# A change to a kernel

A Trainium2 kernel in raw Bass. Each change is traced through the code before it is run; then its result is given, and at the end why.

## The inputs

From the reference program:

~~~python
D_MODEL = 1024
BATCH = 1
SEQ = 256
DEPTH = 2
N_CONV_LAYERS = DEPTH // 2
N_MLA_LAYERS = DEPTH - N_CONV_LAYERS
CONV_WIDTH = 3
V_HEAD_DIM = 128
N_HEADS = D_MODEL // V_HEAD_DIM
QK_NOPE_DIM = 128
QK_ROPE_DIM = 64
KV_LORA_RANK = D_MODEL // 4
Q_LORA_RANK = 3 * D_MODEL // 8
D_FF = -(-8 * D_MODEL // (3 * 256)) * 256
ROPE_THETA = 10000.0
RMS_EPS = 1e-6
Q_BLOCK = 128
DEPTH_2 = 1
EPS = 1e-6
GRID_W = 64
D_MIX = D_MODEL
GLA_HEADS = 4
GLA_DK = 64
GLA_DV = 128
GLA_KEY_WIDTH = GLA_HEADS * GLA_DK
GLA_WIDTH = GLA_HEADS * GLA_DV
GLA_GATE_RANK = 16
GLA_GATE_NORM = 16.0
GLA_CHUNK = 64
ATT_HEADS = 8
ATT_KV_HEADS = 2
ATT_HEAD_DIM = 64
ATT_WIDTH = ATT_HEADS * ATT_HEAD_DIM
ATT_KV_WIDTH = ATT_KV_HEADS * ATT_HEAD_DIM
N_GROUPS = 8
EXPERTS_PER_GROUP = 8
N_EXPERTS = N_GROUPS * EXPERTS_PER_GROUP
TOP_K = 2
D_EXPERT = 512
MOE_BLOCK = 128
D_IN = 2336
_drawn_inputs = setup_inputs
def setup_inputs(seed=0):
    out = dict(first_inputs(seed))
    for name, value in second_inputs(seed + 1).items():
        if name != "x":
            out[name + "_2"] = value
    return out
def setup_inputs(seed=0):
    import zlib
    import numpy as np
    out = dict(_drawn_inputs(seed))
    spreads = {}
    factors = {'conv_ffn_norm_g': 3.571,
     'kv_norm_g': 6.471,
     'kv_latent_norm_g': 5.748,
     'mla_norm_g': 8.0,
     'mla_q_norm_g': 8.0,
     'mla_ffn_norm_g': 3.34,
     'gla_up_fwd_bias_2': 3.766,
     'gla_up_bwd_bias_2': 4.036,
     'gla_out_gain_2': 4.461,
     'q_norm_gain_2': 3.543,
     'k_norm_gain_2': 4.444,
     'att_out_gain_2': 4.831,
     'norm2_gain_2': 2.947,
     'b_group_2': 8.0,
     'b_expert_2': 7.219,
     'final_gain_2': 2.826}
    for name, (base, spread) in spreads.items():
        noise = np.random.default_rng([zlib.crc32(name.encode()), seed]).standard_normal(out[name].shape)
        drawn = base * np.exp(spread * noise) if base else spread * noise
        out[name] = __import__('jax').numpy.asarray(drawn.astype(out[name].dtype))
    for name, factor in factors.items():
        out[name] = (out[name] * factor).astype(out[name].dtype)
    return out
~~~

## The kernel

This version passes the check below. Parts that the changes do not touch are left out, as marked.

~~~python
import concourse.bass as bass
from concourse import mybir
import numpy as np
F32 = mybir.dt.float32
F32R = mybir.dt.float32r
I32 = mybir.dt.int32
U32 = mybir.dt.uint32
ALU = mybir.AluOpType
ACT = mybir.ActivationFunctionType
AX = mybir.AxisListType.X
P = 128
T = 256
TT = T // P
D = 1024
# ... lines 15 to 29 left out
NE = NG * EPG
DE = 512
CAP = 32
QUAD = P // CAP
BIG_NEG = -3.0e38
UNIT = 2048
# ... lines 36 to 73 left out
        at, n = CONST[name]
# ... lines 75 to 86 left out
    for tt in range(TT):
# ... lines 88 to 90 left out
        at = CONST["ax_cos"][0] + 32 * tt
        c[:, at:at + 32] = np.cos(ang)
        at = CONST["ax_sin"][0] + 32 * tt
# ... lines 94 to 98 left out
def program(nc, a, consts_d, out):
    sems, chained = {}, {}
    def s(name):
        name = chained.get(name, name)
        if name not in sems:
            sems[name] = nc.alloc_semaphore(name)
        return sems[name]
# ... lines 106 to 133 left out
    def mark(name, n):
        sem, base = stages.get(name, (name, 0))
        return s(sem), base + n
# ... lines 137 to 145 left out
    late_consts, frow = (nc.alloc_sbuf_tensor_at(name, [P, D], F32, offset=behind + 4 * D * q) for q, name in enumerate(("late_consts", "frow")))
# ... lines 147 to 167 left out
    at = nc.lookup_mloc(x_slots).addr
    xS_hi, xS_lo, xT_hi, xT_lo = (nc.alloc_sbuf_tensor_at(name, [P, KD, T], F32R, offset=at + 4 * UNIT * q)
                                  for q, name in enumerate(("xS_hi", "xS_lo", "xT_hi", "xT_lo")))
    WORK = 14336
    work = sb("work", [P, WORK])
    h = sb("h", [P, TT, D])
    small = sb("small", [P, 248])
# ... lines 175 to 180 left out
    ps = nc.alloc_psum_tensor("ps", [P, 8, 512], F32)
# ... lines 182 to 185 left out
        at, n = CONST[name]
# ... lines 187 to 190 left out
    def wk(at, n):
        assert at + n <= WORK
        return work[:, at:at + n]
    def bank(b, n=512, at=0):
        return ps[:, b, at:at + n]
    def num(u, i=None):
        return u if i is None else i * RAW + u
    def load(sp, u, unit, i=None):
# ... lines 199 to 208 left out
    def pair_hi(act, q):
        u = U_WOUT + q
        act.wait_ge(s(f"raw_full{u % RAW}"), 16 * (u // RAW + 1))
        act.activation(pair_part(q, 0)[0], pair_part(q, 1)[1], ACT.Copy).then_inc(s("hi_done"), 1)
# ... lines 213 to 216 left out
    def split_hi(act, u, n, i=None):
# ... lines 218 to 221 left out
        act.activation(w_split[:, u % SPLIT, 0, 0:n], raw[:, u % RAW, 0:n], ACT.Copy).then_inc(s("hi_done"), 1)
# ... lines 223 to 228 left out
        at = slice(n * half, n * half + n)
        dve.wait_ge(s("hi_done"), u + 1)
        return dve.tensor_tensor(w_split[:, u % SPLIT, 1, at], raw[:, u % RAW, at], w_split[:, u % SPLIT, 0, at].bitcast(F32), ALU.subtract)
    def first_hi(act):
        half = UNIT // 2
        act.wait_ge(s("first_half"), 16)
        act.activation(w_split[:, 0, 0, 0:half], raw[:, 0, 0:half], ACT.Copy).then_inc(s("first_hi"), 1)
        act.wait_ge(s("raw_full0"), 16)
        act.activation(w_split[:, 0, 0, half:UNIT], raw[:, 0, half:UNIT], ACT.Copy).then_inc(s("hi_done"), 1)
    def first_lo(dve):
        half = UNIT // 2
# ... lines 240 to 275 left out
    def by_token(pe, u, outs, x, chunks, k, c, n, first, last_unit, cols=None, i=None, between=None, ready=None, tiles=range(TT)):
        unit_ready(pe, u, i)
        hi, lo = weights(u, k, c)
        for tt in tiles:
# ... lines 280 to 297 left out
        for tt in range(TT):
# ... lines 299 to 342 left out
    SQ = (2048, 8448)
    def square(act, tag, q, tt):
# ... lines 345 to 348 left out
        act.activation(wk(SQ[tag == "n2"], D), x, ACT.Square, accum_out=small[:, tt:tt + 1]).then_inc(s("all_ssq"), 1)
    def norm_act(act, tag, after):
        for tt in range(TT):
# ... lines 352 to 355 left out
        pool.tensor_tensor(small[:, 4 + tt:5 + tt], small[:, 2 + tt:3 + tt], const("half")[:, 0:1], ALU.pow).then_inc(s("all_rstd"), 1)
    def norm_pool(pool, tag):
        for tt in range(TT):
# ... lines 359 to 366 left out
        for tt in range(TT):
# ... lines 368 to 370 left out
        for tt in range(TT):
# ... lines 372 to 376 left out
    def turn_rows(pe, prev, tag, tt, ks):
        pe.wait_ge(*mark(f"{prev}_h", 1 if tt == 0 else 2 + ks[0] // 4))
# ... lines 379 to 385 left out
        for ks in (range(4), range(4, KD)):
# ... lines 387 to 407 left out
    def both_rstd_pool(pool, tag, at=4):
        pool.wait_ge(*mark(f"{tag}_mean", 1))
        pool.tensor_tensor(small[:, at:at + 2], small[:, 2:4], const("half")[:, 0:1].broadcast_to([P, 2]), ALU.pow).then_inc(s("all_rstd"), 1)
# ... lines 411 to 413 left out
        for tt in range(TT):
# ... lines 415 to 418 left out
        for tt in range(TT):
# ... lines 420 to 426 left out
    def operand_act(act, tag, psum_tag, banks, gain, dst, first=0, at=0, also=None):
# ... lines 428 to 435 left out
    def operand_dve(dve, tag, banks, gain, dst, first=0):
# ... lines 437 to 445 left out
    FIRST_ROWS = [("conv_norm", "conv_norm_g"), ("conv_w", "conv_w")]
# ... lines 447 to 453 left out
    def parameter_columns(pe, part, b):
# ... lines 455 to 459 left out
        pe.transpose(bank(b, n), work[0:n, ROW_AT + P * part:ROW_AT + P * part + P], ident[0:n, 0:n]).then_inc(s("pcol_T"), 1)
# ... lines 461 to 463 left out
    CONV_ORDER = (1, 2, 0)
# ... lines 465 to 494 left out
        last = by_token(pe, u, ACC, (aT_hi[:, j % 2], aT_lo[:, j % 2]), [0, 1], 2, D, 512, False, j == JC - 1,
                        between=first_rows(pe, "cv", "ffn1") if j == JC - 1 else None)
        last.then_inc(s("used"), 1)
    def conv_act(act):
# ... lines 499 to 504 left out
        for j in range(JC):
# ... lines 506 to 515 left out
            act.activation(wk(CV, 512), bank(conv_bank(j, 0)), ACT.Copy).then_inc(s("cv_c"), 1)
# ... lines 517 to 586 left out
    def ffn_pe(pe, n, base):
        t = f"ffn{n}"
        prev, after = (("cv", "mla"), ("mla", "n1"))[n - 1]
# ... lines 590 to 598 left out
        def down(u, slot_j, jj, i=None, last_block=False):
            pe.wait_ge(s(f"{t}_alo"), jj)
            last = by_token(pe, u, ACC, (aT_hi[:, slot_j], aT_lo[:, slot_j]), [0, 1], 2, D, 512, False, last_block, i=i,
                            between=first_rows(pe, t, after) if last_block else None)
            last.then_inc(s("used"), 1)
# ... lines 604 to 680 left out
        for first, count, width in groups:
# ... lines 682 to 698 left out
    def rope_tables_dve(dve):
# ... lines 700 to 704 left out
        for tt in range(TT):
# ... lines 706 to 716 left out
        dve.tensor_scalar(ang, ang, -1.0, float(np.pi / 2), ALU.mult, ALU.add).then_inc(s("angles"), 1)
# ... lines 718 to 836 left out
        for tt in range(TT):
# ... lines 838 to 845 left out
        for half in range(2):
# ... lines 847 to 869 left out
    def mla_act(act):
# ... lines 871 to 876 left out
        def latent_squares(units, b, n, at):
# ... lines 878 to 881 left out
            last.then_inc(s("all_ssq"), 1)
# ... lines 883 to 891 left out
        def queries_read(done, first, heads, b):
            act.wait_ge(*done)
            act.activation(wk(QN + T * first, T * heads), ps[:, b:b + heads // 2, :].rearrange("p b n -> p (b n)"), ACT.Copy).then_inc(s("qn_read"), 1)
        def keys_read(q, b):
            act.wait_ge(s("keys"), q + 1)
            act.activation(wk(KN + 1024 * q, 1024), ps[:, b:b + 2, :].rearrange("p b n -> p (b n)"), ACT.Copy).then_inc(s("kn_read"), 1)
        def rotated_read(half):
            act.wait_ge(s("qpe_T"), half + 1)
            act.activation(wk(QPT + 512 * half, 512), bank(half), ACT.Copy).then_inc(s("qpt"), 1)
        def head(t):
# ... lines 902 to 910 left out
            if 1 <= t <= HEADS:
# ... lines 912 to 915 left out
                act.activation(wk(PT + 384 * (v % 2), 384), bank(2, 384), ACT.Copy).then_inc(s("pt_read"), 1)
            if t >= 2:
                v = t - 2
                act.wait_ge(s("att"), v + 1)
                act.activation(xT_hi[:, v, :], bank(3, T, T * (v % 2)), ACT.Copy).then_inc(s("at_hi"), 1)
# ... lines 921 to 924 left out
        act.activation(wk(KPT, T), bank(3, T), ACT.Copy).then_inc(s("kpt"), 1)
# ... lines 926 to 928 left out
        for half in range(2):
# ... lines 930 to 947 left out
    def mla_dve(dve):
# ... lines 949 to 957 left out
        for tt in range(TT):
# ... lines 959 to 966 left out
        for tt in range(TT):
# ... lines 968 to 972 left out
        for tt in range(TT):
# ... lines 974 to 977 left out
        def rotate(b):
# ... lines 979 to 981 left out
            dve.sem_inc(s("qpe"), 1)
# ... lines 983 to 1038 left out
    def end1_dve(dve):
# ... lines 1040 to 1044 left out
        for tt in range(TT):
            dve.tensor_tensor(h[:, tt, :], h[:, tt, :], wk(GROW, D), ALU.mult).then_inc(s("gained"), 1)
# ... lines 1047 to 1051 left out
        for tt in range(TT):
# ... lines 1053 to 1056 left out
    def end1_act(act):
# ... lines 1058 to 1061 left out
        for tt in range(TT):
            act.wait_ge(s("gained"), tt + 1)
            act.activation(wk(D * tt, D), h[:, tt, :], ACT.Square, accum_out=small[:, 6 + tt:7 + tt]).then_inc(s("all_ssq"), 1)
# ... lines 1065 to 1067 left out
        pool.tensor_tensor(small[:, 24:26], small[:, 22:24], const("half")[:, 0:1].broadcast_to([P, 2]), ALU.pow).then_inc(s("all_rstd"), 1)
# ... lines 1069 to 1117 left out
        for tt in range(TT):
# ... lines 1119 to 1122 left out
    def gla_scores_pe(pe):
        pe.wait_ge(*mark("qe_ke", 1))
        pe.wait_ge(*mark("sg_read", 1))
        for d in range(2):
            for n in range(NCH):
                for r in range(2):
                    for par in range(2):
                        rows = slice(64 * par, 64 * par + 64)
# ... lines 1131 to 1144 left out
    def gla_kv_pe(pe):
        pe.wait_ge(*mark("klt", 1))
        for odd in (1, 0):
            if not odd:
                pe.wait_ge(*mark("masked", 1))
            for d, n in ((d, n) for d in range(2) for n in range(NCH) if n % 2 == odd and n != (NCH - 1, 0)[d]):
                rows = slice(64 * (n % 2), 64 * (n % 2) + 64)
# ... lines 1152 to 1162 left out
        for tt in range(TT):
# ... lines 1164 to 1168 left out
    def gla_past_pe(pe):
        for n in range(NCH):
            half = slice(64 * (n % 2), 64 * (n % 2) + 64)
            for r in range(2):
                for par in range(2):
                    rows = slice(64 * par, 64 * par + 64)
# ... lines 1175 to 1183 left out
        for tt in range(TT):
# ... lines 1185 to 1191 left out
    def win_act(act):
# ... lines 1193 to 1197 left out
        for tt in range(TT):
            for r in range(2):
                dst = wk(QK + 640 * tt, 512).rearrange("p (i r c) -> p i r c", r=2, c=AD)[:, :, r, :]
                act.activation(dst, bank(4 + tt, 256, 256 * r).rearrange("p (i c) -> p i c", c=AD), ACT.Copy, scale=row_scale(tt))
            act.activation(wk(QK + 640 * tt + 512, P), bank(7, P, 256 * tt), ACT.Copy, scale=row_scale(tt))
            last = act.activation(wk(AV + P * tt, P), bank(7, P, 256 * tt + P), ACT.Copy, scale=row_scale(tt))
# ... lines 1204 to 1213 left out
        act_step(act, act.activation(blk(5), blk(3), ACT.Exp, scale=-1.0))
# ... lines 1215 to 1218 left out
        for tt in range(TT):
            last = act.activation(wk(SG + 512 * tt, 512), bank(6 + tt), ACT.Silu, scale=row_scale(tt))
# ... lines 1221 to 1223 left out
        act.activation(xw(QT, 1024), ps[:, 0:2, :].rearrange("p b n -> p (b n)"), ACT.Copy)
        act.wait_ge(*mark("akT", 1))
        act.activation(wk(KT, T), bank(2, T), ACT.Copy).then_inc(s("akt"), 1)
        act.wait_ge(*mark("d1d3", 1))
        act.activation(blk(4), blk(2), ACT.Exp).then_inc(s("e"), 1)
        act.activation(blk(6), blk(2), ACT.Exp, scale=-1.0).then_inc(s("e"), 1)
# ... lines 1230 to 1233 left out
        for tt in range(TT):
            last = act.activation(wk(GV + 512 * tt, 512), bank(4 + tt), ACT.Copy, scale=row_scale(tt))
# ... lines 1236 to 1238 left out
    def qk_squares_dve(dve):
        parts = [(A[5], 0, 1024), (A[6], 1024, 256)]
        dve.wait_ge(*mark("qk_read", 1))
        for at, first, n in parts:
            last = dve.tensor_tensor(wk(at, n), wk(QK + first, n), wk(QK + first, n), ALU.mult)
        last.then_inc(s("qk_squared"), 1)
        dve.wait_ge(s("qk_squared"), 1)
        for at, first, n in parts:
            last = dve.tensor_reduce(small[:, 88 + first // AD:88 + (first + n) // AD],
# ... lines 1248 to 1272 left out
        for tt in range(TT):
# ... lines 1274 to 1278 left out
        for tt in range(TT):
# ... lines 1280 to 1286 left out
    def win_dve(dve):
# ... lines 1288 to 1296 left out
        dve.tensor_tensor(work[0:16, ZT:ZT + 512].rearrange("p (z t) -> p z t", z=2), ps[0:16, 6, :].rearrange("p (z t) -> p z t", z=2),
# ... lines 1298 to 1305 left out
        dve.tensor_tensor(wk(GQ, 1024).rearrange("p (q t) -> p q t", q=4), ps[:, 2:4, :].rearrange("p b (q t) -> p (b q) t", q=2),
# ... lines 1307 to 1349 left out
    def gla_masked_dve(dve):
        dve.wait_ge(s("mask_room"), 1)
        dve.wait_ge(*mark("gscores", 1))
        for d in range(2):
            for half in range(2):
                rows = slice(64 * half, 64 * half + 64)
                at = CONST["keep_b" if d else "keep_f"][0]
                mask = cst[rows, at:at + 64].bitcast(U32)[:, None, :].broadcast_to([64, 4, 64])
                for par in range(2):
                    dst = work[rows, A[(3, 7)[d]]:A[(3, 7)[d]] + 1024].rearrange("p (g c) -> p g c", c=2 * P)[:, :, par * P + 64 * half:par * P + 64 * half + 64]
                    src = ps[rows, 6 + par, 256 * d:256 * d + 256].rearrange("p (g c) -> p g c", c=64)
                    last = dve.copy_predicated(dst, mask, src)
        last.then_inc(s("masked"), 1)
    def gla_states_dve(dve):
# ... lines 1364 to 1367 left out
        for q in range(3):
            for d in range(2):
                n = q + 1 if d == 0 else 2 - q
                m = n - 1 if d == 0 else n + 1
                for r in range(2):
# ... lines 1373 to 1375 left out
                    else:
                        prev = wk(A[(5, 8)[d]] + 256 * (m - 1 if d == 0 else m) + DV * r, DV)
                        at = A[2] + 512 * d + T * r + CH * m + LAST[d]
                        last = dve.scalar_tensor_tensor(dst, prev, work[:, at:at + 1], added(d, m, r), ALU.mult, ALU.add)
# ... lines 1380 to 1385 left out
        for tt in range(TT):
# ... lines 1387 to 1397 left out
    def gqa_pe(pe):
        def scores(t):
            c, par = slot(t)
            rows = slice(64 * par, 64 * par + 64)
            for tt in range(TT):
                last = pe.matmul(bank(t % 2, T, T * tt), xw(QT, 1024)[rows, T * c + P * tt:T * c + P * tt + P],
                                 work[rows, KT:KT + T], start=True, stop=True, skip_group_check=True)
# ... lines 1405 to 1412 left out
        def weighted(v):
# ... lines 1414 to 1416 left out
            for tt in range(TT):
                for kk in range(TT):
                    last = pe.matmul(bank(O_BANK, AD, T * tt + AD * (v % 4)), xw(PT2 + 512 * (v % 2) + T * kk + P * tt, P),
                                     wk(AV + P * kk + AD * (v // 4), AD), start=kk == 0, stop=kk == 1, skip_group_check=True)
# ... lines 1421 to 1424 left out
        def part_out(q, tt, part):
            unit_ready(pe, U_WOUT + q)
            hi, lo = weights(U_WOUT + q, 2, D)
            cs = slice(512 * part, 512 * part + 512)
            for i, ch in enumerate((2 * q, 2 * q + 1)):
                last = passes(pe, ACC[tt][part], oT[0][:, ch, tt * P:(tt + 1) * P], oT[1][:, ch, tt * P:(tt + 1) * P],
# ... lines 1431 to 1477 left out
        for tt in range(TT):
# ... lines 1479 to 1481 left out
    def gqa_act(act):
        for t in range(AH + 1):
            if t < AH:
# ... lines 1485 to 1488 left out
                for tt in range(TT):
                    last = act.activation(xw(PB2 + 512 * (t % 2) + T * tt, T), bank(t % 2, T, T * tt), ACT.Exp,
                                          bias=small[:, m + tt:m + tt + 1], scale=AD ** -0.5,
                                          accum_out=small[:, m + 2 + tt:m + 3 + tt])
                last.then_inc(s("aexps"), 1)
            if t == 4:
                act.wait_ge(*mark("past", 1))
                act.activation(blk(0), ps[:, 6:8, :].rearrange("p b n -> p (b n)"), ACT.Copy).then_inc(s("past_read"), 1)
            if t >= 1:
# ... lines 1498 to 1501 left out
                act.activation(xw(PT2 + 512 * (v % 2), 512), bank(P_BANK), ACT.Copy).then_inc(s("apt_read"), 1)
            if t >= 7:
                pair_hi(act, t - 6)
            if t == 1:
                act.wait_ge(*mark("kl_T", 1))
                act.activation(blk(6), ps[:, 4:6, :].rearrange("p b n -> p (b n)"), ACT.Copy).then_inc(s("klt"), 1)
            if t == 4:
                for tt in range(TT):
                    act.wait_ge(*mark("osum", tt + 1))
                    for q in range(4 * tt, 4 * tt + 4):
                        last = act.activation(wk(A[2] + P * q, P), wk(OSUM + P * q, P), ACT.Square, accum_out=small[:, 64 + q:65 + q])
                    last.then_inc(s("all_ssq"), 1)
# ... lines 1514 to 1516 left out
        for tt in range(TT):
            last = act.activation(wk(A[2] + 512 * tt, 512), xw(OA + 512 * tt, 512), ACT.Square, accum_out=small[:, 164 + tt:165 + tt])
        last.then_inc(s("all_ssq"), 1)
        operand_act(act, "mo", "on_T", [(ON_BANK, 2), (ON_BANK + 1, 2)], lambda k: col("att_out", k), oT, first=4)
    def gqa_dve(dve):
# ... lines 1522 to 1565 left out
        for tt in range(TT):
            last = dve.tensor_scalar(xw(ON + 512 * tt, 512), xw(OA + 512 * tt, 512), small[:, 168 + tt:169 + tt], None, ALU.mult)
        last.then_inc(s("on"), 1)
        operand_dve(dve, "mo", [(ON_BANK, 2), (ON_BANK + 1, 2)], lambda k: col("att_out", k), oT, first=4)
# ... lines 1570 to 1574 left out
    GU, SI, AT, YS, ST = 8448, 8704, 8832, 9088, 9600
    N2 = 0
    BLK = D // QUAD
    xstat = wk(XSTAT, 1024).rearrange("p (k m) -> p k m", m=P)
    astat = [wk(AT + 128 * b, 128).rearrange("p (c j m) -> p c j m", c=2, m=CAP) for b in range(2)]
    RANK_BANK, COUNT_BANK = (0, 2), 2
    N2_SUM, N2_MEAN = 4, 6
    def residual(pe, parts):
        for j in parts:
            for tt in range(TT):
                pe.matmul(bank(4 + j, BLK, BLK * tt), ident, h[:, tt, BLK * j:BLK * j + BLK], start=tt == 0, stop=True, skip_group_check=True)
    def first_gather(pe, tt):
        pe.wait_ge(s(("sel_first", "sel")[tt]), 1)
        for half, b in enumerate((3, 1)):
            for k in range(4 * half, 4 * half + 4):
                last = pe.matmul(bank(b, P, (k % 4) * P), h[:, tt, P * k:P * k + P], sel[:, tt, :],
                                 start=tt == k % 4 == 0, stop=tt == 1, skip_group_check=True)
            if tt:
                last.then_inc(s(("x_first", "x_second")[half]), 1)
    def router_pe(pe):
        def logits(tt):
            for k in range(KD):
# ... lines 1597 to 1600 left out
                last = pe.matmul(bank(4 + tt, NG + NE), wk(XT2 + T * k + P * tt, P), wr[:, k, :], start=k == 0, stop=k == KD - 1,
                                 skip_group_check=True)
# ... lines 1603 to 1612 left out
        pe.matmul(bank(RANK_BANK[0], NE), const("before"), a0, start=True, stop=True, skip_group_check=True).then_inc(s("ranks"), 1)
        pe.matmul(bank(RANK_BANK[1], NE), const("ones"), a0, start=True, stop=False, skip_group_check=True)
# ... lines 1615 to 1618 left out
        pe.matmul(bank(RANK_BANK[1], NE), const("before"), a1, start=False, stop=True, skip_group_check=True).then_inc(s("ranks"), 1)
        residual(pe, (0,))
    def x_half(act, quad):
        act.wait_ge(s("x_first"), quad + 1)
        for k in range(4):
            last = act.activation(xstat[:, k, :], bank(3, P, P * k), ACT.Copy, scale=col("norm2", k))
        last.then_inc(s("xa"), 1)
    def router_act(act):
        def squares(tt):
# ... lines 1628 to 1630 left out
            act.activation(wk(SQ[1], D), h[:, tt, :], ACT.Square, accum_out=tiny[:, N2_SUM + tt:N2_SUM + tt + 1]).then_inc(s("all_ssq"), 1)
        def turned(tt, b):
            act.wait_ge(*mark("n2_T", 4 * tt + b + 1))
            for q in range(2):
                last = act.activation(wk(XT2 + 512 * b + T * q + P * tt, P), bank(b, P, T * q + P * tt), ACT.Copy, scale=col("norm2", 2 * b + q))
# ... lines 1636 to 1644 left out
        for tt in range(TT):
            m = 40 * tt
            act.wait_ge(s("gmax"), tt + 1)
            act.activation(wk(TMP + 16 * tt, NG), wk(LG + 72 * tt, NG), ACT.Exp, bias=small[:, m + 8:m + 9],
                           accum_out=small[:, m + 9:m + 10]).then_inc(s("gsum"), 1)
        for tt in range(TT):
# ... lines 1651 to 1653 left out
    def router_dve(dve):
        def add_part(q):
# ... lines 1656 to 1660 left out
            src = ps[:, 4 + 2 * tt + at // 512:4 + 2 * tt + (at + n) // 512, :].rearrange("p b n -> p (b n)")
# ... lines 1662 to 1667 left out
        def mean(tt):
            dve.wait_ge(*mark("n2_ssq", tt + 1))
            dve.tensor_scalar(tiny[:, N2_MEAN + tt:N2_MEAN + tt + 1], tiny[:, N2_SUM + tt:N2_SUM + tt + 1], 1.0 / D, EPS, ALU.mult, ALU.add)\
                .then_inc(s("all_mean"), 1)
# ... lines 1672 to 1675 left out
        mean(0)
        add_part(2)
        turned(1, 1)
        mean(1)
# ... lines 1680 to 1710 left out
        def first_select(tt):
# ... lines 1712 to 1714 left out
            dve.tensor_tensor(sel[:, tt, :].rearrange("p (j m) -> p j m", j=QUAD), iota[:, None, 1:CAP + 1].broadcast_to([P, QUAD, CAP]),
                              wk(RANK + NE * tt, QUAD)[:, :, None].broadcast_to([P, QUAD, CAP]), ALU.is_equal)\
# ... lines 1717 to 1725 left out
    def by_tile(at, n=1):
        return small[:, 0:80].rearrange("p (t c) -> p t c", c=40)[:, :, at:at + n]
    def choices_dve(dve):
# ... lines 1729 to 1735 left out
        for tt in range(TT):
            last = dve.tensor_scalar(wk(GATE + NE * tt, NE), wk(ONE + 128 * tt, NE), by_tile(36)[:, tt, :], None, ALU.mult)
        dve_step(dve, last)
        for tt in range(TT):
# ... lines 1740 to 1744 left out
        more = T // CAP - 1
        for q in range(more):
            last = dve.tensor_scalar(small[:, 131 + q:132 + q], small[:, 130:131], float(CAP * (q + 1)), None, ALU.is_gt)
# ... lines 1748 to 1752 left out
    def round_count(eng):
        return eng.value_load(rounds_i[0:1, 0:1], min_val=1, max_val=T // CAP)
# ... lines 1755 to 1760 left out
    QUADS = NE // QUAD
# ... lines 1762 to 1767 left out
    RING_FROM, IN_RING = 3 * FIRST_STEP - 1, 6
    assert LOOPS * LOOP + FIRST_STEP == NE - 2 and LOOP == QUAD
# ... lines 1770 to 1778 left out
    def expert_loop(eng, r, step):
        with eng.Fori(0, LOOPS) as i:
            for q in range(FIRST_STEP, FIRST_STEP + LOOP):
                step(i * LOOP + q, r * NE + i * LOOP + q, r * QUADS + i * (LOOP // QUAD) + q // QUAD, q, True, (r, i))
    def one_step(step, r, e, more):
        i = LOOPS if e >= FIRST_STEP else 0
        step(e, r * NE + e, r * QUADS + e // QUAD, e - i * LOOP, more, (r, i))
    def slot_of(d):
# ... lines 1787 to 1792 left out
        if k in (2, 9):
            return wk(0 if k == 2 else OUT_AT, 2 * UNIT).rearrange("p (u n) -> p u n", u=2)
        if k in (3, 4):
            at = X_SLOT + (0 if k == 4 else 2 * UNIT)
            return x_slots[:, at:at + 2 * UNIT].rearrange("p (u n) -> p u n", u=2)
        at = RAW + 2 * ((U_WOUT + 1 + k - 6) % SPLIT)
        return ring[:, at:at + 2, :]
    APART_LOADS = 3
    def apart_chunk(k):
        at = (wk(XT2, D), wk(XT2 + D, D), frow[:, :], late_consts[:, :])[k]
# ... lines 1803 to 1814 left out
    def moe_sp(sp):
# ... lines 1816 to 1826 left out
        def whole(d, at):
            sp.dma_start(slot_of(d), a["moe_units"][bass.ds(at, 1)].rearrange("a p (u n) -> p (a u) n", u=2)).then_inc(landed(d), 16)
        def apart(r):
            def chunk(dst, k, n):
                sp.dma_start(dst, a["moe_units"][APART, :, D * k:D * (k + n)]).then_inc(landed(APART), 16)
# ... lines 1832 to 1839 left out
            chunk(frow[:, :], 2, 1)
        def refill(r, d):
            sp.wait_ge(s("moe_read"), r * DOUBLES + last_in(d) + 1)
            whole(d, d)
        def one_round(r):
            if not isinstance(r, int):
                sp.wait_ge(s("combined"), r + 1)
# ... lines 1847 to 1860 left out
            sp.wait_ge(s("moe_read"), r * DOUBLES + (APART + 1))
            sp.dma_start(frow[:, :], a["final_gain_2"][None, :].broadcast_to([P, D])).then_inc(s("rows_loaded"), 16)
            first = RING_FROM + IN_RING
            with sp.Fori(0, (DOUBLES - 1 - first) // IN_RING) as i:
                for k in range(IN_RING):
                    sp.wait_ge(s("moe_read"), r * DOUBLES + i * IN_RING + (last_in(first + k) + 1))
                    whole(first + k, i * IN_RING + (first + k))
            sp.wait_ge(s("moe_read"), r * DOUBLES + last_in(DOUBLES - 1) + 1)
            for half, sem in ((0, landed(DOUBLES - 1)), (1, s("moe_last"))):
                sp.dma_start(slot_of(DOUBLES - 1)[:, half, :], a["moe_units"][DOUBLES - 1, :, UNIT * half:UNIT * half + UNIT]).then_inc(sem, 16)
            if isinstance(r, int):
# ... lines 1872 to 1879 stand in the diff
        def up_like(at, d, b, lane, half):
            if d == APART:
                pe.wait_ge(landed(d), at[0] * (16 * APART_LOADS) + 16 * APART_LOADS)
                w = [apart_chunk(k) for k in range(4)]
            else:
                w = double(at, d).rearrange("p u (k s c) -> p (u k) s c", k=2, s=2)
                w = [w[:, k] for k in range(4)]
            for k in range(4):
                for j in range(QUAD):
                    last = pe.matmul(ps[CAP * j:CAP * j + CAP, b, 0:BLK], xstat[:, 4 * half + k, CAP * lane:CAP * lane + CAP],
# ... lines 1890 to 1904 stand in the diff
            for k in range(4 * half, 4 * half + 4):
                for tt in range(TT):
                    last = pe.matmul(bank(b, P, (k % 4) * P), h[:, tt, P * k:P * k + P], sel[:, tt, :],
                                     start=tt == 0, stop=tt == 1, skip_group_check=True)
            last.then_inc(s(("x_first", "x_second")[half]), 1)
        def turn(E, par, b):
            pe.wait_ge(s("gu_read"), E + 1)
            pe.wait_ge(s("tsel"), E + 1)
            for c in range(2):
                pe.transpose(bank(b, P, P * c), wk(GU + P * c, P), ident)
# ... lines 1915 to 1929 stand in the diff
                pe.wait_ge(s("xa"), quad + 1)
            up_like(at, d, par, lane, 0)
            pe.wait_ge(s("y_out"), E)
            turn(E - 1, 1 - par, T_BANK)
            if q >= 2:
                combine(par)
# ... lines 1936 to 1943 left out
            down(at, d + 2, T_BANK, 1 - par)
        def one_round(r):
            g, quad = r * NE, r * QUADS
            if isinstance(r, int):
                first_gather(pe, 1)
                for tt in range(TT):
                    last = pe.matmul(bank(COUNT_BANK, NE), const("ones"), wk(AA + NE * tt, NE), start=tt == 0, stop=tt == 1, skip_group_check=True)
# ... lines 1951 to 1971 left out
            up_like(at, d, 1, QUAD - 1, 0)
            pe.wait_ge(s("y_out"), g + (NE - 1))
            turn(g + (NE - 2), 0, T_BANK)
            combine(1)
            up_like(at, d + 1, 1, QUAD - 1, 1)
            pe.wait_ge(s("a_mul"), g + (NE - 1))
# ... lines 1978 to 1991 stand in the diff
        act.activation(tiny[:, 2:3], cst[:, 0:1], ACT.Silu)
        act.sem_inc(s("y_out"), 1)
        def gu_out(at, d, par):
            act.wait_ge(s("moe_read"), doubles_before(at, d + 2))
            act.activation(wk(GU, BLK), bank(par, BLK), ACT.Copy).then_inc(s("gu_read"), 1)
        def turned(E, par, b):
            act.wait_ge(s("gu_T"), E + 1)
            act.activation(wk(ST + 256 * par, 256), bank(b, 256, 256), ACT.Copy)
            act.activation(wk(SI, 128).rearrange("p (c j m) -> p c j m", c=2, j=2),
                           bank(b, 256).rearrange("p (c s j m) -> p c s j m", c=2, s=2, j=2)[:, :, 0, :, :], ACT.Silu).then_inc(s("si"), 1)
        def y_out(at, d, par, b):
            act.wait_ge(s("moe_read"), doubles_before(at, d + 1))
            act.activation(wk(YS + BLK * par, BLK), bank(b, BLK), ACT.Copy).then_inc(s("y_out"), 1)
        def step(e, E, quad, q, more, at):
            d, par, lane = 3 * q - 1, q % 2, q % QUAD
# ... lines 2007 to 2010 left out
            y_out(at, d + 2, 1 - par, T_BANK)
        def one_round(r):
# ... lines 2013 to 2021 left out
                act.wait_ge(s("rounds"), 1)
                n = round_count(act)
            one_step(step, r, NE - 2, False)
            at, q = (r, LOOPS), NE - 1 - LOOPS * LOOP
            d = 3 * q - 1
            turned(g + (NE - 2), 0, T_BANK)
# ... lines 2028 to 2042 stand in the diff
        gain2 = pcol[:, ROWS["norm2"] + 4:ROWS["norm2"] + 8]
        def column(at, e, tt, n=1):
            if isinstance(e, int):
                return wk(at + NE * tt + e, n)
            return work[:, bass.ds(e + (at + NE * tt), n)]
        def select(e, quad):
            for tt in range(TT):
                chosen = dve.tensor_tensor(sel[:, tt, :].rearrange("p (j m) -> p j m", j=QUAD),
                                           const("iota")[:, None, 1:CAP + 1].broadcast_to([P, QUAD, CAP]),
                                           column(RANK, e, tt, QUAD)[:, :, None].broadcast_to([P, QUAD, CAP]), ALU.is_equal)
# ... lines 2053 to 2057 left out
        def places(e, par):
            for tt in range(TT):
                last = dve.tensor_scalar(wk(TSEL + 256 * par + P * tt, P).rearrange("p (j m) -> p j m", j=QUAD),
                                         const("iota")[:, None, 1:CAP + 1].broadcast_to([P, QUAD, CAP]), column(RANK, e, tt), column(GATE, e, tt),
# ... lines 2062 to 2067 left out
        def a_mul(E, par, b):
            dve.wait_ge(s("si"), E + 1)
            dve.tensor_tensor(astat[par], bank(b, 256).rearrange("p (c s j m) -> p c s j m", c=2, s=2, j=2)[:, :, 1, :, :],
                              wk(SI, 128).rearrange("p (c j m) -> p c j m", c=2, j=2), ALU.mult).then_inc(s("a_mul"), 1)
        def step(e, E, quad, q, more, at):
            par, lane = q % 2, q % QUAD
# ... lines 2074 to 2079 left out
        def one_round(r):
# ... lines 2081 to 2092 left out
                dve.wait_ge(s("rounds"), 1)
                n = round_count(dve)
            one_step(step, r, NE - 2, False)
            a_mul(g + (NE - 2), 0, T_BANK)
            places(NE - 1, 1)
            a_mul(g + (NE - 1), 1, X_BANK)
            dve.tensor_scalar(wk(RANK, 2 * NE), wk(RANK, 2 * NE), -float(CAP), None, ALU.add).then_inc(s("next_ranks"), 1)
# ... lines 2100 to 2147 stand in the diff
        def load_rows(eng, names):
            for name, src in names:
                v = a[src]
                v = v.rearrange({1: "(k p) -> k p", 2: "a (k p) -> (a k) p", 3: "a b (k p) -> (a b k) p"}[len(v.shape)], p=P)
                first = names is FIRST_ROWS
                row = ROWS[name] - (0 if first else N_FIRST)
                at = ROW_AT + (0 if first else P)
                eng.dma_start(work[row:row + v.shape[0], at:at + P], v).then_inc(s("first_params" if first else "params"), 16)
        @block.sync
        def _(sp):
            for tt in range(TT):
                sp.dma_start(h[:, tt, :], a["x"][0, P * tt:P * tt + P, :]).then_inc(s(f"h_loaded{tt}"), 16)
            first, half = conv_unit(CONV_ORDER[0], 0)[0], UNIT // 2
            sp.dma_start(raw[:, 0, 0:half], first[:, 0:half]).then_inc(s("first_half"), 16)
            sp.dma_start(raw[:, 0, half:UNIT], first[:, half:UNIT]).then_inc(s("raw_full0"), 16)
# ... lines 2163 to 2170 left out
            for base, n, units, first in ((U_FFN1, 1, mla_units, U_MLA), (U_FFN2, 2, win_units, U_WIN)):
# ... lines 2172 to 2175 left out
                        j = i * 2 + (1 + q)
                        load(sp, base + 2 + 3 * q, ffn_unit(n, 0, j), i)
                        load(sp, base + 3 + 3 * q, ffn_unit(n, 1, j), i)
                        load(sp, base + 4 + 3 * q, ffn_unit(n, 2, i * 2 + q), i)
                load(sp, base + N_FFN - 1, ffn_unit(n, 2, JF - 1))
                for q, unit in enumerate(units):
                    load(sp, first + q, unit)
            for q in range(2):
                load_pair(sp, q, wout_units[q])
# ... lines 2185 to 2190 stand in the diff
        def _(pool):
            pool.memset(zeros[:, :].bitcast(F32), 0.0).then_inc(s("zeros"), 1)
            pool.wait_ge(s("ident_loaded"), 16)
            norm_pool(pool, "cv")
            pool.wait_ge(s("consts_loaded"), 16)
            load_rows(pool, OTHER_ROWS)
            with nc.allow_non_contiguous_dma(reason="256 words"):
                pool.dma_start(pos_i[:, :], a["positions"][0].rearrange("(t p) -> p t", p=P)).then_inc(s("params"), 16)
# ... lines 2199 to 2222 left out
                pool.tensor_tensor(tiny[:, N2 + tt:N2 + tt + 1], tiny[:, N2_MEAN + tt:N2_MEAN + tt + 1], const("half")[:, 0:1], ALU.pow)\
# ... lines 2224 to 2260 left out
def columns(w, starts, width):
    return np.stack([w[:, c:c + width].reshape(-1, P, width).transpose(1, 0, 2).reshape(P, -1) for c in starts])
def rows(w, starts, height):
    return np.stack([w[r:r + height].reshape(-1, P, w.shape[1]).transpose(1, 0, 2).reshape(P, -1) for r in starts])
def in_turn(*units):
    return np.stack(units, axis=1).reshape(-1, P, units[0].shape[2])
def packed_weights(v):
# ... lines 2268 to 2270 left out
    out["conv_units"] = in_turn(*(columns(w, [kind * D + c for c in every(D, 256)], 256) for kind in range(3)),
                                rows(v["conv_w_out"][0], every(D, 256), 256))
    for n, name in ((1, "conv_ffn"), (2, "mla_ffn")):
        w = v[name + "_w13"][0]
        out[f"ffn{n}_units"] = in_turn(*(columns(w, [kind * DFF + c for c in every(DFF, 256)], 256) for kind in range(2)),
                                       rows(v[name + "_w2"][0], every(DFF, 256), 256))
    out["dq_units"] = rows(v["mla_w_dq"][0], every(D, 512), 512)
    out["dkv_units"] = rows(v["w_dkv"], every(D, 512), 512)
    heads = v["mla_w_uq"][0].reshape(QR, HEADS, NOPE + ROPE)
    plain, turned = heads[:, :, 0:NOPE].reshape(QR, HEADS * NOPE), heads[:, :, NOPE:].reshape(QR, HEADS * ROPE)
# ... lines 2281 to 2284 left out
    out["wo_units"] = rows(v["mla_w_o"][0], every(D, 256), 256)
    w = v["w_in_2"][0]
    out["win_gate_units"] = columns(w, [1536], 160)
    halves_of = lambda at: rows(w[:, at:at + 512], every(D, 512), 512)
    out["win_units"] = np.concatenate([columns(w, [2080], 256), halves_of(1568), columns(w, [0, 256], 256), halves_of(1024), halves_of(512)])
    out["wout_units"] = rows(v["w_out_2"][0], every(D, 256), 256)
    up = np.stack([v[name][0].reshape(NE, 4, 2, P, DE).transpose(0, 1, 3, 2, 4) for name in ("w_gate_2", "w_up_2")], axis=4)
    up = up.reshape(NE, 2, 2, P, UNIT).transpose(0, 1, 3, 2, 4).reshape(NE, 2, P, 2 * UNIT)
    down = v["w_down_2"][0].reshape(NE, 4, P, D).transpose(0, 2, 1, 3).reshape(NE, P, 2 * UNIT)
# ... lines 2294 to 2300 stand in the diff
_INS = ["x", "positions", "conv_norm_g", "conv_w_in", "conv_w", "conv_w_out", "conv_ffn_norm_g", "conv_ffn_w13",
        "conv_ffn_w2", "kv_norm_g", "w_dkv", "kv_latent_norm_g", "w_ukv", "mla_norm_g", "mla_w_dq", "mla_q_norm_g",
        "mla_w_uq", "mla_w_o", "mla_ffn_norm_g", "mla_ffn_w13", "mla_ffn_w2", "final_norm_g", "norm1_gain_2",
        "w_in_2", "gla_up_fwd_2", "gla_up_fwd_bias_2", "gla_up_bwd_2", "gla_up_bwd_bias_2", "gla_out_gain_2",
        "q_norm_gain_2", "k_norm_gain_2", "att_out_gain_2", "w_out_2", "norm2_gain_2", "w_group_2", "b_group_2",
        "w_expert_2", "b_expert_2", "w_gate_2", "w_up_2", "w_down_2", "final_gain_2"]
def kernel(**inputs):
# ... lines 2308 to 2311 left out
    given = {name: np.asarray(inputs[name]) for name in _INS}
    units = packed_weights(given)
    for name, v in [(n, v) for n, v in given.items() if n not in PACKED] + list(units.items()):
        v = np.ascontiguousarray(v)
# ... lines 2316 to 2323 left out
~~~

## The check

Each version is built for the chip and then run in the instruction-level simulator with its race detector on. The run must end, and the outputs must be finite and agree with the reference within bounds. A version can fail by a data race, a semaphore race, a deadlock, NaN or inf, wrong values, a read of memory that it has not written, or a refusal by the build. The simulator fills memory that was never written with NaN and refuses most reads of bytes that still belong to an earlier tile.

## Change 1, to the kernel above

~~~diff
--- before.py
+++ after.py
@@ -1872,8 +1872,10 @@
                 sp.wait_ge(s("rounds"), 1)
                 return round_count(sp)
         rounds(sp, one_round)
+    HALF = D // 2
     def moe_pe(pe):
         pe.sem_inc(s("combined"), 1)
+        pe.sem_inc(s("half_combined"), 1)
         def double(at, d):
             pe.wait_ge(landed(d), turn_of(at, d) * 16)
             return slot_of(d)
@@ -1890,15 +1892,20 @@
                                      w[k][:, j // 2, BLK * (j % 2):BLK * (j % 2) + BLK], start=half == k == 0, stop=half == 1 and k == 3,
                                      skip_group_check=True)
             last.then_inc(s("moe_read"), 1)
-        def down_part(w, ks, b, par):
-            for k in ks:
+        def down(at, d, b, par):
+            w = double(at, d).rearrange("p u (k c) -> p (u k) c", k=2)
+            for k in range(4):
                 for j in range(QUAD):
                     last = pe.matmul(ps[CAP * j:CAP * j + CAP, b, 0:BLK], astat[par][:, k % 2, k // 2, :], w[:, k, BLK * j:BLK * j + BLK],
                                      start=k == 0, stop=k == 3, skip_group_check=True)
+            last.then_inc(s("moe_read"), 1)
+        def last_down(w, half):
+            for k in range(4):
+                for j in range(2):
+                    rows = slice(CAP * (2 * half + j), CAP * (2 * half + j) + CAP)
+                    last = pe.matmul(ps[rows, 0, 0:BLK], astat[1][:, k % 2, k // 2, :], w[:, half, HALF * k + BLK * j:HALF * k + BLK * j + BLK],
+                                     start=k == 0, stop=k == 3, skip_group_check=True)
             return last
-        def down(at, d, b, par):
-            w = double(at, d).rearrange("p u (k c) -> p (u k) c", k=2)
-            down_part(w, range(4), b, par).then_inc(s("moe_read"), 1)
         def gather(quad, half, b):
             if half == 0:
                 pe.wait_ge(s("sel"), quad + 1)
@@ -1915,15 +1922,14 @@
             for tt in range(TT):
                 last = pe.transpose(bank(b, P, 2 * P + P * tt), wk(TSEL + 256 * par + P * tt, P), ident)
             last.then_inc(s("gu_T"), 1)
-        def combine(par, final=False):
+        def combine(par, blocks=range(QUAD)):
             for tt in range(TT):
-                for j in range(QUAD):
+                for j in blocks:
                     rows = slice(CAP * j, CAP * j + CAP)
                     at = ST + 256 * par + P * tt
                     last = pe.matmul(bank(4 + j, BLK, BLK * tt), work[rows, at:at + P], work[rows, YS + BLK * par:YS + BLK * par + BLK],
                                      start=False, stop=True, skip_group_check=True)
-            if final:
-                last.then_inc(s("combined"), 1)
+            return last
         def step(e, E, quad, q, more, at):
             d, par, lane = 3 * q - 1, q % 2, q % QUAD
             if lane == 0:
@@ -1978,14 +1984,17 @@
             turn(g + (NE - 1), 1, X_BANK)
             down(at, d + 2, T_BANK, 0)
             pe.wait_ge(s("a_mul"), g + NE)
-            w = double(at, d + 3).rearrange("p u (k c) -> p (u k) c", k=2)
-            down_part(w, range(2), 0, 1)
+            w = double(at, d + 3)
+            last_down(w, 0).then_inc(s("half_down"), 1)
             pe.wait_ge(s("y_out"), g + NE)
-            combine(0)
+            combine(0, (0, 1))
+            pe.wait_ge(s("half_y"), r + 1)
+            combine(1, (0, 1)).then_inc(s("half_combined"), 1)
+            combine(0, (2, 3))
             pe.wait_ge(s("moe_last"), r * 16 + 16)
-            down_part(w, range(2, 4), 0, 1).then_inc(s("moe_read"), 1)
+            last_down(w, 1).then_inc(s("moe_read"), 1)
             pe.wait_ge(s("y_out"), g + (NE + 1))
-            combine(1, True)
+            combine(1, (2, 3)).then_inc(s("combined"), 1)
             return n
         rounds(pe, one_round)
     def moe_act(act):
@@ -2028,15 +2037,18 @@
             gu_out(at, d, 1)
             turned(g + (NE - 1), 1, X_BANK)
             y_out(at, d + 2, 0, T_BANK)
+            act.wait_ge(s("half_down"), r + 1)
+            act.activation(work[0:2 * CAP, YS + BLK:YS + 2 * BLK], ps[0:2 * CAP, 0, 0:BLK], ACT.Copy).then_inc(s("half_y"), 1)
             return n
         def last_out(done):
             act.wait_ge(s("moe_read"), done * DOUBLES)
-            act.activation(wk(YS + BLK, BLK), bank(0, BLK), ACT.Copy).then_inc(s("y_out"), 1)
+            act.activation(work[2 * CAP:P, YS + BLK:YS + 2 * BLK], ps[2 * CAP:P, 0, 0:BLK], ACT.Copy).then_inc(s("y_out"), 1)
         n = one_round(0)
         with act.If(n > 1):
             with act.Fori(1, n) as r:
                 last_out(r)
                 one_round(r)
+        end_squares(act, 0, n)
         last_out(n)
         return n
     def moe_dve(dve):
@@ -2100,48 +2112,47 @@
             dve.wait_ge(s("next_ranks"), r + 1)
             return n
         return rounds(dve, one_round)
-    HALF = D // 2
     def part_sums(tt, part):
         return ps[:, 4 + 2 * part:6 + 2 * part, BLK * tt:BLK * tt + BLK]
     def part_of(x, part):
         return x[:, HALF * part:HALF * part + HALF].rearrange("p (j n) -> p j n", j=2)
+    def end_squares(act, part, n):
+        act.wait_ge(s(("half_combined", "combined")[part]), n + 1)
+        for tt in range(TT):
+            act.activation(part_of(wk(SQ[0] + D * tt, D), part), part_sums(tt, part), ACT.Square, scale=1.0 / 32,
+                           accum_out=small[:, 2 * part + tt:2 * part + tt + 1]).then_inc(s("all_ssq"), 1)
     def end_act(act, n):
-        act.wait_ge(s("combined"), n + 1)
-        for tt in range(TT):
-            for part in range(2):
-                if (tt, part) != (0, 0):
-                    act.wait_ge(s("gained_out"), 1 if tt == 0 else 2)
-                act.activation(part_of(wk(SQ[0] + D * tt, D), part), part_sums(tt, part), ACT.Square, scale=1.0 / 32,
-                               accum_out=small[:, 2 * part + tt:2 * part + tt + 1]).then_inc(s("all_ssq"), 1)
+        end_squares(act, 1, n)
+        act.wait_ge(s("gained_out"), 2)
+        act.wait_ge(*mark("end_rstd", 1))
+        act.activation(h[:, 0, 0:HALF], h[:, 0, 0:HALF], ACT.Copy, scale=small[:, 6:7]).then_inc(s("result_act"), 1)
+        act.wait_ge(s("gained_out"), 3)
         act.wait_ge(*mark("end_rstd", TT))
         act.activation(h[:, 1, HALF:D], h[:, 1, HALF:D], ACT.Copy, scale=small[:, 7:8]).then_inc(s("result_act"), 1)
-        act.wait_ge(s("result_act"), 1)
+        act.wait_ge(s("result_act"), 2)
         act.dma_start(out[0, P:T, HALF:D], h[:, 1, HALF:D]).then_inc(s("stored"), 16)
     def end_pool(pool):
         for tt in range(TT):
             pool.wait_ge(*mark("end_mean", tt + 1))
             pool.tensor_tensor(small[:, 6 + tt:7 + tt], small[:, 4 + tt:5 + tt], const("half")[:, 0:1], ALU.pow).then_inc(s("all_rstd"), 1)
     def end_dve(dve, n):
-        def gained(part):
-            dve.tensor_tensor(part_of(h[:, 1, :], part), part_sums(1, part), part_of(frow[:, :], part), ALU.mult).then_inc(s("gained_out"), 1)
+        def gained(tt, part):
+            dve.tensor_tensor(part_of(h[:, tt, :], part), part_sums(tt, part), part_of(frow[:, :], part), ALU.mult).then_inc(s("gained_out"), 1)
         def mean(tt):
-            dve.wait_ge(*mark("end_ssq", 2 * tt + 2))
+            dve.wait_ge(*mark("end_ssq", 3 + tt))
             dve.scalar_tensor_tensor(small[:, 4 + tt:5 + tt], small[:, tt:tt + 1], EPS, small[:, 2 + tt:3 + tt], ALU.add, ALU.add)                .then_inc(s("all_mean"), 1)
-        def first_rows_out(part):
-            return dve.scalar_tensor_tensor(part_of(h[:, 0, :], part), part_sums(0, part), small[:, 6:7], part_of(frow[:, :], part),
-                                            ALU.mult, ALU.mult)
         dve.wait_ge(s("rows_loaded"), n * 16)
+        dve.wait_ge(s("half_combined"), n + 1)
+        gained(1, 0)
+        gained(0, 0)
         dve.wait_ge(s("combined"), n + 1)
-        gained(1)
-        dve.wait_ge(*mark("end_ssq", 1))
-        gained(0)
+        gained(1, 1)
         mean(0)
+        mean(1)
         dve.wait_ge(*mark("end_rstd", 1))
-        dve.wait_ge(*mark("end_ssq", 3))
-        first_rows_out(0)
-        mean(1)
-        first_rows_out(1).then_inc(s("result"), 1)
-        dve.wait_ge(s("gained_out"), 2)
+        dve.scalar_tensor_tensor(part_of(h[:, 0, :], 1), part_sums(0, 1), small[:, 6:7], part_of(frow[:, :], 1), ALU.mult, ALU.mult)\
+            .then_inc(s("result"), 1)
+        dve.wait_ge(s("gained_out"), 1)
         dve.wait_ge(*mark("end_rstd", 2))
         dve.tensor_scalar(h[:, 1, 0:HALF], h[:, 1, 0:HALF], small[:, 7:8], None, ALU.mult).then_inc(s("result"), 1)
     with nc.Block() as block:
@@ -2185,6 +2196,8 @@
             moe_sp(sp)
             for tt, width in ((0, D), (1, HALF)):
                 sp.wait_ge(s("result"), tt + 1)
+                if tt == 0:
+                    sp.wait_ge(s("result_act"), 1)
                 sp.dma_start(out[0, P * tt:P * tt + P, 0:width], h[:, tt, 0:width]).then_inc(s("stored"), 16)
             sp.wait_ge(s("stored"), 48)
         @block.gpsimd
@@ -2294,7 +2307,8 @@
     stream = [up[0, 0], up[0, 1]]
     for e in range(1, NE):
         stream += [up[e, 0], up[e, 1], down[e - 1]]
-    out["moe_units"] = np.stack(stream + [down[NE - 1]])
+    last = v["w_down_2"][0, NE - 1].reshape(4, P, 2, D // 2).transpose(1, 2, 0, 3).reshape(P, 2 * UNIT)
+    out["moe_units"] = np.stack(stream + [last])
     return out
 PACKED = ["conv_w_in", "conv_w_out", "conv_ffn_w13", "conv_ffn_w2", "mla_ffn_w13", "mla_ffn_w2", "mla_w_dq", "w_dkv", "mla_w_uq",
           "w_ukv", "mla_w_o", "w_in_2", "w_out_2", "w_gate_2", "w_up_2", "w_down_2"]
~~~

### Trace

1. The hunks, in order.
   - `moe_pe` start: a new semaphore `half_combined`, raised to 1; `HALF` is moved up.
   - `down_part` becomes `down` plus `last_down`, which writes bank 0, 64 partitions per half.
   - `combine` takes `blocks` and returns its last matmul.
   - PE tail: `half_down`, `half_y`, `half_combined` and `combined`, over banks 0 and 4 to 7.
   - ACT tail: two partial copies of bank 0 into `YS`, and `end_squares(act, 0, n)` placed before `last_out(n)`.
   - End: `end_squares`, `end_act` and `end_dve` are rewritten. They touch banks 4 to 7, `small` 0 to 7, `h`, and the scratch at `SQ[0]`.
   - SP: an added wait on `result_act`.
   - Host: the last down unit is repacked.

2. Packing. `reshape(4, P, 2, 512).transpose(1, 2, 0, 3)` gives, per partition, half, then k, then 512 columns. `last_down` reads `w[:, half, HALF * k + BLK * j : ...]`. For half 1, k 3, j 1 that is elements 1792 to 2047 of the second 2048, which are output columns 768 to 1023 of chunk 3. The output rows are 96 to 127, block 3. The stationary operand is `astat[1][:, k % 2, k // 2, :]`, the same chunk mapping as `down`. The values agree.

3. Semaphore counts with n = 1.
   - `half_combined` is 1 from the start and 2 after `combine(1, (0, 1))`; both readers wait for n + 1 = 2.
   - `half_down` and `half_y` rise once per round and are awaited at r + 1.
   - `y_out` starts at 1 and gets 63 rises in the round, so `g + NE` = 64 is met. `last_out` makes 65, awaited by the last `combine`.
   For a middle round r = 1 the same arithmetic shifts by one round.

4. Can ACT block PE by running `end_squares(act, 0, n)` before `last_out(n)`? It needs `half_combined`, which PE raises after `y_out` = 64 and `half_y` = 1. ACT issues both of those earlier. PE then needs `moe_last` from a DMA, raises `moe_read`, and `last_out` follows. No cycle appears.

5. Bank 0. Half 0 writes partitions 0 to 63, and `half_down` sits on its last matmul. ACT copies `ps[0:64, 0, 0:256]` and raises `half_y`. PE waits for `half_y` before `combine(1, (0, 1))`, hence before `last_down(w, 1)` writes partitions 64 to 127. `last_out` reads those after `moe_read`. Each `start` clears only its own quadrants and this bank. The start partition 64 with 64 rows is regular. The bank closes by these waits.

6. Banks 4 to 7 between PE and the readers. `combine(..., (0, 1))` writes banks 4 and 5 for both `tt`, and the `half_combined` rise is on the last of them. Afterwards, of these banks, PE writes only banks 6 and 7. Readers of part 0 use `ps[:, 4:6, ...]`, so PE does not meet them. Part 1 reads follow `combined`.

7. Do ACT and DVE meet in banks 4 and 5? ACT runs:
   `act.wait_ge(s(("half_combined", "combined")[part]), n + 1)`, then for tt 0 and 1 a Square from `part_sums(tt, 0)`.
   DVE runs:
   `dve.wait_ge(s("half_combined"), n + 1)`, `gained(1, 0)`, `gained(0, 0)`, reading `part_sums(1, 0)` and `part_sums(0, 0)`.
   With tt = 0 ACT reads columns 0 to 255 of banks 4 and 5; DVE with tt = 1 reads columns 256 to 511 of the same two banks, all 128 partitions. The columns are disjoint, but the Trainium skill's PSUM page says that two engines on one bank × quadrant at once collide, ScalarE read with VectorE read included and at disjoint columns.

8. Does another wait separate them? DVE's other one is `rows_loaded` at 16 n, from a DMA issued at an earlier `moe_read`; it says nothing of ACT. ACT has no wait on `gained_out` before either Square. Both streams start from one release. The removed block held precisely the separating waits: `act.wait_ge(s("gained_out"), 1 if tt == 0 else 2)`, `dve.wait_ge(*mark("end_ssq", 1))` and `dve.wait_ge(*mark("end_ssq", 3))`. Formerly ACT was in banks 4 and 5 while DVE was in 6 and 7, then they exchanged. That alternation is gone.

9. The same on part 1. ACT's `end_squares(act, 1, n)` and DVE's `gained(1, 1)` both follow `combined` = n + 1 and both read banks 6 and 7. ACT starts with tt 0, DVE uses tt 1. Nothing orders these either. The later DVE read in `scalar_tensor_tensor` waits for `end_rstd`, which depends on `mean(0)` at `end_ssq` 3. ACT's fourth Square may still run then, although `mean(1)` at `end_ssq` 4 stands in front of it on DVE and closes that pair.

10. The scratch of the early squares. Part 0 writes `work` columns 2048 to 2559 and 3072 to 3583. Slots with k = 2 use `wk(0, 4096)`. Whether the last double, still being read by `last_down(w, 1)`, can be there depends on the omitted lines of `slot_of`, so this stays undecided.

11. The end stores. `mean(0)` adds `small` 0 and 2 after three sums; `mean(1)` adds 1 and 3 after four. ACT scales `h[:, 0, 0:512]` after `gained_out` 2 and `end_rstd` 1; SP stores tile 0 after `result` 1 and `result_act` 1. ACT scales `h[:, 1, 512:]` after `gained_out` 3 and `end_rstd` 2, then waits `result_act` 2 before its DMA. DVE's last op waits for `gained_out` 1. The three stores still total 48. The data in SBUF are covered.

12. Weighing. Values, counts and liveness hold. The fault met first is the unordered ACT and DVE access to PSUM banks 4 and 5 right after `half_combined`, repeated on banks 6 and 7. One release starts both engines, so overlap is expected on ordinary schedules. The residual doubt is whether the detector reports two reads of one bank. A bank conflict is the forecast.

Verdict before the run: it fails with a data race (chance of passing: 15 in 100).

### Result

The version failed with a data race.

~~~text
PsumBankConflict: PSUM bank conflict (core 0): Activation READ(ps) and the earlier DVE READ(ps) both use PSUM bank 4, partitions 0-31, and nothing orders them: the earlier instruction is DVE instruction #902 and engine Activation is only synchronized with DVE instructions through #899.
Prior Instruction I-3184 : DVE TensorTensor out=[dt.float32@h_set:[[2048, 128], [1, 512]]] in=[dt.float32@ps_set+2048:[[4096, 128], [512, 2], [1, 256]], dt.float32@frow_50_set:[[1024, 128], [1, 512]]] op=AluOpType.mult  update:S[gained_out]++1
Current Instruction I-1748 : ACT Activation wait:S[half_combined]>=R[Activation_tmp_1744] out=[dt.float32@work_set+2048:[[14336, 128], [1, 512]], dt.float32@small_set:[[248, 128], [1, 1]]] in=[dt.float32@ps_set+2048:[[4096, 128], [512, 2], [1, 256]], 0, 0.03125, 0] func=ActivationFunctionType.Square  update:S[all_ssq]++1
~~~

## Trying a fix

Steps 7 and 8 found this fault: DVE #902, `gained(1, 0)`, and the Activation Square I-1748 share bank 4 unordered. Step 9 names its twin in banks 6 and 7. In both, DVE must wait until the Squares of that part have finished: `end_ssq` 2, then 4.

~~~diff
--- before.py
+++ after.py
@@ -2144,10 +2144,11 @@
         dve.wait_ge(s("rows_loaded"), n * 16)
         dve.wait_ge(s("half_combined"), n + 1)
+        dve.wait_ge(*mark("end_ssq", 2))
         gained(1, 0)
         gained(0, 0)
         dve.wait_ge(s("combined"), n + 1)
-        gained(1, 1)
         mean(0)
         mean(1)
+        gained(1, 1)
         dve.wait_ge(*mark("end_rstd", 1))
         dve.scalar_tensor_tensor(part_of(h[:, 0, :], 1), part_sums(0, 1), small[:, 6:7], part_of(frow[:, :], 1), ALU.mult, ALU.mult)\
~~~

Both Squares of part 0 finish before DVE enters banks 4 and 5. `mean(1)` waits for `end_ssq` 4, so `gained(1, 1)` follows both Squares of part 1. No Square waits for `gained_out`, so no cycle arises, and the counts 1, 2 and 3 keep their meaning. The remaining risk is the early scratch writes of step 10, whose overlap with a weight slot depends on left-out lines of `slot_of`; a slot elsewhere looks likelier. Chance of passing: 86 in 100.

The patched version passed the check.

The patched version passed (not run on a chip). The patch cures the fault, giving up the overlap of DVE's `gained` reads with the Squares of the same part. The part 1 hunk was not tested alone. "DVE #902, `gained(1, 0)`" is false: the message's operands start at bank 4's first column and `h`'s tile 0, so #902 is `gained(0, 0)`. "must wait" is too strong: Squares waiting on `gained_out` would also serve. The forecast on `slot_of` guessed at left-out lines.

## Why change 1 failed

The Trainium skill's PSUM page gives the rule: a ScalarE read and a VectorE read of one bank and quadrant at once raise `PSUM_COLLISION`, disjoint columns included, and colliding readers mostly get wrong data. Before the change, ACT and DVE took turns over the two bank pairs through `gained_out` and `end_ssq`. On a chip the same fault would arise wherever the reads overlap (not run).

The trace in hindsight. The forecast was right, by the real cause. Steps 7 and 8 decided it.

Step 7 chose `gained(1, 0)` as the partner; the message names `gained(0, 0)`, which step 7 also lists, in the same banks. The result settles the doubt in step 12: the checker does report two reads of one bank.

Step 9's second pair, the part 1 Squares against `gained(1, 1)`, is in no message. By the code it is the same fault; the patched version orders it, since DVE reads part 1 only after `end_ssq` 4. Step 10 rested on left-out lines of `slot_of`; the early squares are unchanged in the patched version, which passed in the simulator.

To carry over. When a change lets two of TensorE, ScalarE and VectorE access PSUM with no wait between them, list the banks and quadrants each touches until a wait orders them. Accesses of two engines to one bank and quadrant need an order, two reads included, and waits removed with an old block may have been that order.
